# A change to a kernel

A Trainium2 kernel in raw Bass. Each change is traced through the code before it is run; then its result is given, and at the end why.

## The inputs

From the reference program:

~~~python
D_MODEL = 1024
BATCH = 1
SEQ = 512
DEPTH = 2
CHUNK = 64
Q_BLOCK = 128
N_MIXERS = 2
N_CONV_LAYERS = (DEPTH + 1) // 2
N_ATTN_LAYERS = DEPTH // 2
CONV_WIDTH = 31
N_HEADS = 8
HEAD_DIM = D_MODEL // N_HEADS // 2
V_DIM = 2 * HEAD_DIM
N_GROUPS = 4
EXPERTS_PER_GROUP = 8
N_EXPERTS = N_GROUPS * EXPERTS_PER_GROUP
TOP_K = 2
D_EXPERT = D_MODEL // 2
ROW_BLOCK = 256
EPS = 1e-6
kernel_name = "hybrid_conv_diffattn_hmoe"
_drawn_inputs = setup_inputs
def setup_inputs(seed: int = 0) -> dict:
    key = jax.random.key(seed)
    ks = iter(jax.random.split(key, 32))
    f32 = jnp.float32
    def nrm(shape, scale):
        return jax.random.normal(next(ks), shape, f32) * scale
    def gain(shape):
        return 1.0 + nrm(shape, 0.02)
    D, NC, NA = D_MODEL, N_CONV_LAYERS, N_ATTN_LAYERS
    return {
        "x": nrm((BATCH, SEQ, D), 1.0),
        "norm1_g": gain((DEPTH, D)),
        "norm2_g": gain((DEPTH, D)),
        "conv_w_in": nrm((NC, D, 2 * D), D ** -0.5),
        "conv_b_in": nrm((NC, 2 * D), 0.02),
        "conv_dw": nrm((NC, CONV_WIDTH, D), CONV_WIDTH ** -0.5),
        "conv_dw_b": nrm((NC, D), 0.02),
        "conv_ln_g": gain((NC, D)),
        "conv_ln_b": nrm((NC, D), 0.02),
        "conv_w_out": nrm((NC, D, D), D ** -0.5),
        "conv_b_out": nrm((NC, D), 0.02),
        "attn_w_qkv": nrm((NA, D, 3 * D), D ** -0.5),
        "attn_q_g": gain((NA, HEAD_DIM)),
        "attn_k_g": gain((NA, HEAD_DIM)),
        "attn_lq1": nrm((NA, HEAD_DIM), 0.1),
        "attn_lk1": nrm((NA, HEAD_DIM), 0.1),
        "attn_lq2": nrm((NA, HEAD_DIM), 0.1),
        "attn_lk2": nrm((NA, HEAD_DIM), 0.1),
        "attn_subln_g": gain((NA, V_DIM)),
        "attn_w_o": nrm((NA, D, D), D ** -0.5),
        "moe_w_grp": nrm((DEPTH, D, N_GROUPS), D ** -0.5),
        "moe_b_grp": nrm((DEPTH, N_GROUPS), 0.01),
        "moe_w_exp": nrm((DEPTH, D, N_EXPERTS), D ** -0.5),
        "moe_b_exp": nrm((DEPTH, N_EXPERTS), 0.01),
        "moe_w1": nrm((DEPTH, N_EXPERTS, D, D_EXPERT), D ** -0.5),
        "moe_w3": nrm((DEPTH, N_EXPERTS, D, D_EXPERT), D ** -0.5),
        "moe_w2": nrm((DEPTH, N_EXPERTS, D_EXPERT, D), D_EXPERT ** -0.5),
    }
def setup_inputs(seed=0):
    import zlib
    import numpy as np
    out = dict(_drawn_inputs(seed))
    spreads = {}
    factors = {'attn_q_g': 4.045,
     'attn_k_g': 3.078,
     'attn_lq1': 5.234,
     'attn_subln_g': 2.832,
     'moe_b_grp': 8.0,
     'moe_b_exp': 3.95}
    for name, (base, spread) in spreads.items():
        noise = np.random.default_rng([zlib.crc32(name.encode()), seed]).standard_normal(out[name].shape)
        drawn = base * np.exp(spread * noise) if base else spread * noise
        out[name] = __import__('jax').numpy.asarray(drawn.astype(out[name].dtype))
    for name, factor in factors.items():
        out[name] = (out[name] * factor).astype(out[name].dtype)
    return out
~~~

## The kernel

This version passes the check below. Parts that the changes do not touch are left out, as marked.

~~~python
import math
from contextlib import ExitStack
import concourse.bass as bass
from concourse import mybir
F32 = mybir.dt.float32
F16 = mybir.dt.float16
BF16 = mybir.dt.bfloat16
I32 = mybir.dt.int32
ALU = mybir.AluOpType
ACT = mybir.ActivationFunctionType
AX = mybir.AxisListType
P = 128
D = 1024
T = 512
NT = T // P
NC = D // P
# ... lines 17 to 25 left out
EXPERTS = GROUPS * PER_GROUP
D_EXPERT = 512
ROUTES = GROUPS + EXPERTS
SLOTS = 64
ASSIGN = 2 * T
OVER = (ASSIGN - 1) // (SLOTS + 1)
TILES = EXPERTS + OVER
STEPS = T // SLOTS - 1
RING = 6
UNIT = 4096
BIG = 3.0e38
# ... lines 37 to 43 stand in the diff
def trunk(nc, x, norm1_g, norm2_g, conv_w_in, conv_b_in, conv_dw, conv_dw_b, conv_ln_g, conv_ln_b,
          conv_w_out, conv_b_out, attn_w_qkv, attn_q_g, attn_k_g, attn_lq1, attn_lk1, attn_lq2,
          attn_lk2, attn_subln_g, attn_w_o, moe_w_grp, moe_b_grp, moe_w_exp, moe_b_exp, moe_w1,
          moe_w3, moe_w2, out):
    ctx = ExitStack()
    def sb(name, shape, dt=F32):
        return ctx.enter_context(nc.sbuf_tensor(name, shape, dt))
    def sem(name):
        return ctx.enter_context(nc.semaphore(name))
    with ctx:
        x_res = sb("x_res", [P, NT, D])
        hT = sb("hT", [P, NC, T])
        ring = sb("ring", [P, RING, UNIT])
        area1 = sb("area1", [P, UNIT])
        area2 = sb("area2", [P, UNIT])
        area3 = sb("area3", [P, UNIT])
        scratch = sb("scratch", [P, 5632])
# ... lines 61 to 64 left out
        iota_tile = sb("iota_tile", [P, TILES])
# ... lines 66 to 73 left out
        ones16 = sb("ones16", [P, P], F16)
        before16 = sb("before16", [P, P], F16)
        norm_g = sb("norm_g", [P, 2 * LAYERS, NC])
        w_route = sb("w_route", [P, LAYERS, NC, ROUTES])
        b_route = sb("b_route", [1, LAYERS, ROUTES])
        chan = sb("chan", [P, NC, TAPS + 5])
# ... lines 80 to 84 left out
        gain_sb = sb("gain_sb", [P, LAYERS, NC])
        ctl = sb("ctl", [1, 1 + OVER], I32)
        rows_in = sb("rows_in", [P, TILES], I32)
        rows_out = sb("rows_out", [P, TILES], I32)
        at_in = sb("at_in", [P, 2], I32)
        at_out = sb("at_out", [P, 2], I32)
        banks2 = [ctx.enter_context(nc.psum_tensor(f"banks{2 * i}_{2 * i + 1}", [P, 2, 512], F32)) for i in range(4)]
        bank = [banks2[i // 2][:, i % 2, :] for i in range(8)]
        xn_dram = [nc.dram_tensor(f"xn_dram{l}", [2 * T, D // 2], F32, kind="Internal").ap() for l in range(LAYERS)]
        y_dram = [nc.dram_tensor(f"y_dram{l}", [2 * ASSIGN, D // 2], F32, kind="Internal").ap() for l in range(LAYERS)]
        def small_at(a, n=1):
            return small[:, a:a + n]
        ssq, std, rstd = small_at(0, NT), small_at(4, NT), small_at(8, NT)
# ... lines 98 to 103 stand in the diff
        ssq_done, std_done, xn_done = sem("ssq_done"), sem("std_done"), sem("xn_done")
        xt_ready, xt_taken = sem("xt_ready"), sem("xt_taken")
        x_done = sem("x_done")
        chan_ready, chan_taken = sem("chan_ready"), sem("chan_taken")
        glu_ready, gate_done, u_done = sem("glu_ready"), sem("gate_done"), sem("u_done")
        tap_made, tap_added, conv_done, sq_done = sem("tap_made"), sem("tap_added"), sem("conv_done"), sem("sq_done")
        stats_ready, ln_var, ln_std, ln_x, ln_done = sem("stats_ready"), sem("ln_var"), sem("ln_std"), sem("ln_x"), sem("ln_done")
        mix_ready = sem("mix_ready")
        xn_stored, logits_ready, exp_in, exp_done = sem("xn_stored"), sem("logits_ready"), sem("exp_in"), sem("exp_done")
        picks_done, ranks_ready, hot_done, lists_ready, lists_done = (
            sem("picks_done"), sem("ranks_ready"), sem("hot_done"), sem("lists_ready"), sem("lists_done"))
        qk_ready, qk_sq, qk_ss, qk_root, qk_rec, qk_rs_ready, qk_scaled, qk_done = (
            sem("qk_ready"), sem("qk_sq"), sem("qk_ss"), sem("qk_root"), sem("qk_rec"), sem("qk_rs_ready"),
            sem("qk_scaled"), sem("qk_done"))
        v_ready, v_done = sem("v_ready"), sem("v_done")
        s_ready, m_done, p_done, a_done = sem("s_ready"), sem("m_done"), sem("p_done"), sem("a_done")
        aT_ready, aT_done, o_ready, o_done, o_sq = sem("aT_ready"), sem("aT_done"), sem("o_ready"), sem("o_done"), sem("o_sq")
        on_std, on_done, oT_ready, oT_done = sem("on_std"), sem("on_done"), sem("oT_ready"), sem("oT_done")
        lam_sum, lam_exp = sem("lam_sum"), sem("lam_exp")
        names = ("xT_ready", "xT_taken", "up_ready", "silu_done", "h_done", "hid_ready", "hid_taken", "y_ready", "y_taken")
        main = [{n: sem(f"{n}_main{l}") for n in names} for l in range(LAYERS)]
        over = [{n: sem(f"{n}_over{l}") for n in names} for l in range(LAYERS)]
        xe_loaded = [[sem(f"xe_loaded{l}_{s}") for s in range(2)] for l in range(LAYERS)]
        y_stored = [[sem(f"y_stored{l}_{s}") for s in range(2)] for l in range(LAYERS)]
        over_xe = [sem(f"over_xe{l}") for l in range(LAYERS)]
        over_y = [sem(f"over_y{l}") for l in range(LAYERS)]
        over_w = [sem(f"over_w{l}") for l in range(LAYERS)]
        over_w2 = [sem(f"over_w2{l}") for l in range(LAYERS)]
        at_copied = [sem(f"at_copied{l}") for l in range(LAYERS)]
        at_copied_over = [sem(f"at_copied_over{l}") for l in range(LAYERS)]
        moe_over = sem("moe_over")
        waits_alone = sem("waits_alone")
        y_loaded = [sem(f"y_loaded{t}") for t in range(NT)]
        out_stored = sem("out_stored")
        def alone(eng):
            eng.sem_inc(waits_alone, 1)
        block = ctx.enter_context(nc.Block())
        def unit(n):
            return ring[:, n % RING, :]
        def loaded(eng, n):
            eng.wait_ge(unit_loaded[n % RING], 32 * (n // RING + 1))
        def cols_dram(w, c0, width=512):
            v = w[:, c0:c0 + width].rearrange("(h p j) n -> h p j n", h=2, j=4)
            return [v[h] for h in range(2)]
# ... lines 148 to 150 left out
        def w_chunks(n):
            return unit(n).rearrange("p (c n) -> p c n", c=NC)
        xn = area1[:].rearrange("p (t f) -> p t f", t=NT)
        sq_ct = area1[:].rearrange("p (c t) -> p c t", c=NC)
        uT = area2[:].rearrange("p (c t) -> p c t", c=NC)
        chan_rows = area3[0:TAPS + 5, 0:D]
        b_out = area3[0:1, 3072:3072 + D]
        PAD = TAPS - 1
        u_buf = [scratch[:, b * (T + PAD):(b + 1) * (T + PAD)] for b in range(2)]
        base = 2 * (T + PAD)
        sg = [scratch[:, base + b * T:base + (b + 1) * T] for b in range(2)]
        tap = [scratch[:, base + (2 + b) * T:base + (3 + b) * T] for b in range(TAP_BUFS)]
        pacc = [scratch[:, base + (5 + b) * T:base + (6 + b) * T] for b in range(2)]
        acc2 = scratch[:, base + 7 * T:base + 8 * T]
        ln_mu = area3[:, 1024:1024 + T]
        ln_r = area3[:, 1024 + T:1024 + 2 * T]
        ln_t = area3[:, 1024 + 2 * T:1024 + 3 * T]
        xe = [scratch[:, s * 512:(s + 1) * 512] for s in range(2)]
        xeT = [scratch[:, 1024 + s * 512:1536 + s * 512].rearrange("p (j h k) -> p j h k", j=4, h=2) for s in range(2)]
        s_sb = [scratch[:, 2048 + s * 512:2560 + s * 512] for s in range(2)]
# ... lines 171 to 176 stand in the diff
        tmp = r2(384, NT * EXPERTS).rearrange("p (t e) -> p t e", t=NT)
        pick = [r2(512 + 128 * k, 128).rearrange("p (t e) -> p t e", t=NT) for k in range(2)]
        both = r2(768, 64).bitcast(F16).rearrange("p (t e) -> p t e", t=NT)
        rank = r2(896, 128).rearrange("p (t e) -> p t e", t=NT)
        count = r2(1024, EXPERTS)
# ... lines 182 to 189 left out
        v4 = lambda k: r2(1440 + NT * k, NT)
        v8 = lambda k: r2(1504 + 2 * NT * k, 2 * NT)
        over_cmp = r2(1600, OVER * EXPERTS)
        over_e = r2(2080, OVER + 1)
        list_f = r2(2100, TILES)
# ... lines 195 to 202 stand in the diff
        vh = [r.rearrange("p (b f) -> p b f", b=NT) for r in ring3[4:6]]
        oh = [r.rearrange("p (b f) -> p b f", b=NT) for r in ring3[6:8]]
        oT = area2[:].rearrange("p (h t) -> p h t", h=HEADS)
        qk_sqb = [area1[:, c * T:(c + 1) * T] for c in range(2)]
        qk_rs_wide = [area1[:, (4 + c) * T:(5 + c) * T] for c in range(2)]
        qk_g_sb = [area1[:, (2 + c) * T:(3 + c) * T] for c in range(2)]
        p_sb = [scratch[:, b * 1024:(b + 1) * 1024].rearrange("p (c k) -> p c k", c=2) for b in range(3)]
        a_sb = [scratch[:, 3072 + b * 512:3584 + b * 512] for b in range(2)]
        aT = [scratch[:, 4096 + b * 512:4608 + b * 512] for b in range(2)]
        junk = scratch[:, 4608:5632]
# ... lines 213 to 218 left out
        mx = scratch[:, 5120:5120 + 64].rearrange("p (i c) -> p i c", c=2)
        ps = scratch[:, 5184:5184 + 64].rearrange("p (i c) -> p i c", c=2)
        r1c = scratch[:, 5248:5248 + 32]
        o_ssq = scratch[:, 5280:5280 + 32]
        o_std = scratch[:, 5312:5312 + 32]
        o_r = scratch[:, 5344:5344 + 32]
        o_rn = scratch[:, 5376:5376 + 32]
        o_junk = scratch[:, 5408:5408 + P]
        qk_std = scratch[:, 5536:5536 + 4 * NT]
        qk_rs = scratch[:, 5552:5552 + 4 * NT]
# ... lines 229 to 236 left out
        def _(sp):
            def load_unit(dst, halves, done):
                for h in range(2):
                    sp.dma_start(dst[h], halves[h]).then_inc(done, 16)
            def chunk_halves(u):
                return [u[:, h * UNIT // 2:(h + 1) * UNIT // 2].rearrange("p (c n) -> p c n", c=4) for h in range(2)]
            def flat_halves(u):
                return [u[:, h * UNIT // 2:(h + 1) * UNIT // 2] for h in range(2)]
            def mix_unit(n, src):
                load_unit(chunk_halves(unit(n)), src, unit_loaded[n % RING])
            def moe_weights(l, freed, meanwhile):
                n0 = FIRST[l] + MIX_UNITS[l]
                w1v = moe_w1[l].rearrange("e (h p j) n -> e h p (j n)", h=2, j=4)
                w3v = moe_w3[l].rearrange("e (h p j) n -> e h p (j n)", h=2, j=4)
# ... lines 251 to 267 stand in the diff
                    e = sp.value_load(ctl[0:1, bass.ds(j + 1, 1)], min_val=0, max_val=EXPERTS - 1)
                    for k, w in enumerate(expert_units(e)):
                        load_unit(flat_halves(unit(n0 + MOE_UNITS + k)), w, over_w[l] if k < 2 else over_w2[l])
                with sp.If(n_over > 0):
                    sp.wait_ge(main[l]["y_ready"], EXPERTS - 1)
                    over_tile(0)
                meanwhile()
                with sp.If(n_over > 1):
                    with sp.Fori(1, n_over) as j:
                        sp.wait_ge(over[l]["y_ready"], j)
                        alone(sp)
                        over_tile(j)
            w_in, w_out = conv_w_in[0], conv_w_out[0]
            for t in range(NT):
                sp.dma_start(x_res[:, t, :], x[0, t * P:(t + 1) * P, :]).then_inc(x_loaded[t], 16)
                if t == 0:
                    sp.dma_start(norm_g[:, 0, :], norm1_g[0].rearrange("(h p j) -> p h j", h=2, j=4)).then_inc(gain_loaded, 16)
            mix_unit(0, cols_dram(w_in, 0))
            mix_unit(1, cols_dram(w_in, D))
            sp.dma_start(chan_rows[0:TAPS, :], conv_dw[0]).then_inc(params_loaded, 16)
            for r, vec in enumerate((conv_dw_b, conv_ln_g, conv_ln_b)):
                sp.dma_start(chan_rows[TAPS + r:TAPS + r + 1, :], vec).then_inc(params_loaded, 16)
            sp.dma_start(chan_rows[TAPS + 3:TAPS + 5, :], conv_b_in[0].rearrange("(r n) -> r n", r=2)).then_inc(params_loaded, 16)
            sp.dma_start(b_out, conv_b_out).then_inc(params_loaded, 16)
            mix_unit(2, cols_dram(w_in, 512))
            mix_unit(3, cols_dram(w_in, D + 512))
            for n in range(2):
                mix_unit(4 + n, rows_dram(w_out, n * 512))
            for n, g in ((1, norm2_g[0]), (2, norm1_g[1]), (3, norm2_g[1])):
                sp.dma_start(norm_g[:, n, :], g.rearrange("(h p j) -> p h j", h=2, j=4)).then_inc(route_loaded, 16)
            for s, (lo, vec) in enumerate(((0, attn_q_g), (64, attn_q_g), (0, attn_k_g), (64, attn_k_g))):
                sp.dma_start(qk_g[lo:lo + 64, s // 2:s // 2 + 1], vec[0].rearrange("(p o) -> p o", o=1)).then_inc(route_loaded, 16)
            sp.dma_start(sub_g[:], attn_subln_g[0].rearrange("(p o) -> p o", o=1)).then_inc(route_loaded, 16)
            for s, vec in enumerate((attn_lq1, attn_lk1, attn_lq2, attn_lk2)):
                sp.dma_start(lam_in[:, s, :], vec.to_broadcast([P, HEAD_DIM])).then_inc(route_loaded, 16)
            for l in range(LAYERS):
                for h in range(2):
                    rows = lambda w: w[l].rearrange("(h p j) n -> p h j n", h=2, j=4)[:, h]
                    sp.dma_start(w_route[:, l, 4 * h:4 * h + 4, 0:GROUPS], rows(moe_w_grp)).then_inc(route_loaded, 16)
                    sp.dma_start(w_route[:, l, 4 * h:4 * h + 4, GROUPS:ROUTES], rows(moe_w_exp)).then_inc(route_loaded, 16)
                sp.dma_start(b_route[:, l, 0:GROUPS], moe_b_grp[l:l + 1, :]).then_inc(route_loaded, 16)
                sp.dma_start(b_route[:, l, GROUPS:ROUTES], moe_b_exp[l:l + 1, :]).then_inc(route_loaded, 16)
            n0 = FIRST[1]
# ... lines 311 to 326 stand in the diff
            moe_weights(1, [(v_ready, 4), (qk_ready, 15), (qk_ready, 16), (v_ready, 8)] + [(mix_ready, 16)] * 2,
                        lambda: None)
            for t in range(NT):
                sp.wait_ge(x_done, 12 + t + 1)
                sp.dma_start(out[0, t * P:(t + 1) * P, :], x_res[:, t, :]).then_inc(out_stored, 16)
            sp.wait_ge(out_stored, 16 * NT)
        @block.gpsimd
        def _(pool):
# ... lines 335 to 354 left out
            link(g.iota(iota_tile[:], [[1, TILES]], base=0, channel_multiplier=0, allow_small_or_imprecise_dtypes=True))
# ... lines 356 to 366 left out
            for ct in range(NC):
# ... lines 368 to 373 left out
            def moe_rows(l):
                m, o = main[l], over[l]
                def gather(s, e, wait_at):
                    g.tensor_copy(at_in[:, s:s + 1], rows_in[:, bass.ds(e, 1)]).then_inc(at_copied[l], 1)
                    pool.wait_ge(at_copied[l], wait_at)
                    alone(pool)
                    g.indirect_dma_start(out=xe[s], out_offset=None, in_=xn_dram[l][:, :],
                                         in_offset=bass.IndirectOffsetOnAxis(ap=at_in[:, s:s + 1], axis=0),
                                         bounds_check=2 * T - 1, oob_is_err=False).then_inc(xe_loaded[l][s], 16)
                def scatter(s, e, wait_at):
                    g.tensor_copy(at_out[:, s:s + 1], rows_out[:, bass.ds(e, 1)]).then_inc(at_copied[l], 1)
                    pool.wait_ge(at_copied[l], wait_at)
                    pool.wait_ge(m["y_taken"], e + 1)
                    alone(pool)
                    g.indirect_dma_start(out=y_dram[l][:, :],
                                         out_offset=bass.IndirectOffsetOnAxis(ap=at_out[:, s:s + 1], axis=0),
                                         in_=y_sb[s], in_offset=None,
                                         bounds_check=2 * ASSIGN - 1, oob_is_err=False).then_inc(y_stored[l][s], 16)
                pool.wait_ge(lists_done, l + 1)
                pool.wait_ge(xn_stored, 16 * NT * (l + 1))
                for s in range(2):
                    link(g.memset(xe[s], 0.0))
# ... lines 396 to 425 stand in the diff
        @block.scalar
        def _(act):
            a = nc.scalar
            linked = [0]
            def link(ins):
# ... lines 431 to 447 left out
            def gate(ct):
                act.wait_ge(glu_ready, ct + 1)
# ... lines 450 to 452 left out
            for ct in range(NC):
# ... lines 454 to 456 left out
                for w in range(POOL_TAPS):
# ... lines 458 to 461 left out
                    a.activation(dst, u_buf[ct % 2][:, w:w + T], ACT.Copy, scale=chan[:, ct, w:w + 1]).then_inc(tap_made, 1)
                    if w == POOL_TAPS // 2 and ct + 1 < NC:
# ... lines 464 to 466 left out
            squares(NC - 1)
            act.wait_ge(ln_var, 1)
            a.activation(ln_r, ln_t, ACT.Sqrt, bias=eps[:]).then_inc(ln_std, 1)
            for ct in range(NC):
# ... lines 471 to 473 left out
            def route(l):
                n = N_MOE[l]
                for t in range(NT):
                    norm_stats(n, t)
                    act.wait_ge(xn_done, 4 * n + t + 1)
                    act.dma_start(xn_dram[l][2 * t * P:2 * (t + 1) * P, :].rearrange("(p h) f -> p h f", h=2),
                                  xn[:, t, :].rearrange("p (h f) -> p h f", h=2)).then_inc(xn_stored, 16)
# ... lines 481 to 484 left out
            def silu_of(sems, s, e1):
                act.wait_ge(sems["up_ready"], e1)
                a.activation(s_sb[s][SLOTS:P, :], bank[2 + s][0:SLOTS, :], ACT.Silu).then_inc(sems["silu_done"], 1)
            def take_y(sems, s, e1):
                act.wait_ge(sems["y_ready"], e1)
# ... lines 490 to 506 stand in the diff
                for s in range(2):
                    act.wait_ge(y_stored[l][s], 16 * (EXPERTS // 2))
                act.wait_ge(moe_over, l + 1)
                for t in range(NT):
                    act.dma_start(y_in[t], y_dram[l][4 * t * P:4 * (t + 1) * P, :].rearrange("(p r) f -> p (r f)", r=4)
# ... lines 512 to 584 left out
        def _(dve):
# ... lines 586 to 653 left out
            def add_mix(l):
                for t in range(NT):
                    for n in range(2):
                        k = 8 * l + 2 * t + n
                        dve.wait_ge(mix_ready, k + 1)
# ... lines 659 to 668 left out
            def route(l):
                bt = lambda ap, k: ap.unsqueeze(2).to_broadcast([P, ap.shape[1], k])
                dve.wait_ge(logits_ready, l + 1)
# ... lines 672 to 712 left out
                link(v.tensor_tensor(cmp_e, bt(count, STEPS), steps[:].unsqueeze(1).to_broadcast([P, EXPERTS, STEPS]), ALU.is_gt))
# ... lines 714 to 717 left out
                link(v.tensor_tensor(oc, tiles_inc[0:1, :].unsqueeze(1).to_broadcast([1, OVER, EXPERTS]),
                                     iota_tile[0:1, 0:OVER].unsqueeze(2).to_broadcast([1, OVER, EXPERTS]), ALU.is_le))
                link(v.tensor_reduce(over_e[0:1, 1:OVER + 1], oc, AX.X, ALU.add))
                link(v.tensor_copy(over_e[0:1, 0:1], tiles_inc[0:1, EXPERTS - 1:EXPERTS]))
                link(v.tensor_scalar(ctl[:], over_e[0:1, :], float(EXPERTS), None, ALU.min))
# ... lines 723 to 736 left out
                link(v.tensor_tensor(hot_slot, iota_slot[:].unsqueeze(1).to_broadcast([P, 2 * NT, P]), bt(v8(4), P), ALU.is_equal))
                link(v.tensor_tensor(hot_tile, iota_tile[:].unsqueeze(1).to_broadcast([P, 2 * NT, TILES]), bt(v8(5), TILES), ALU.is_equal))
                v.tensor_tensor(hot_tile, hot_tile, bt(assign1[:].rearrange("p k t -> p (k t)"), TILES), ALU.mult).then_inc(hot_done, 1)
                dve.wait_ge(lists_ready, l + 1)
                link(v.tensor_scalar(list_pad, bank[4][:, 256:256 + TILES], 0.0, FAR, ALU.is_equal, ALU.mult))
                link(v.tensor_scalar(list_f, bank[4][:, 256:256 + TILES], 2.0, half_m2[:], ALU.mult, ALU.add))
                link(v.tensor_tensor(rows_out[:], list_f, list_pad, ALU.add))
                link(v.tensor_scalar(list_i, rows_out[:], 1, 0x7FFFFFFE, ALU.logical_shift_right, ALU.bitwise_and))
                link(v.tensor_scalar(list_j, rows_out[:], 1, None, ALU.bitwise_and))
                v.tensor_tensor(rows_in[:], list_i, list_j, ALU.bitwise_or).then_inc(lists_done, 1)
            def take_xT(l, sems, s, e1):
                n = N_MOE[l]
                dve.wait_ge(sems["xT_ready"], e1)
                v.tensor_tensor(xeT[s].rearrange("p j h k -> p (j h) k"),
                                bank[s][:].rearrange("p (c k) -> p c k", k=SLOTS),
                                gain_jh[n], ALU.mult).then_inc(sems["xT_taken"], 1)
# ... lines 753 to 758 stand in the diff
            for l in range(LAYERS):
                n = N_MOE[l]
                g8 = gain_sb[:, l, :]
# ... lines 762 to 781 stand in the diff
                        if t >= 3:
                            take_hT(N_PRE[l + 1], t - 3)
                    dve.wait_ge(y_loaded[t], 16 * (l + 1))
                    for k in range(2):
                        ins = v.scalar_tensor_tensor(x_res[:, t, :], y_in[t][:, k * D:(k + 1) * D], gates[:, k, t:t + 1],
# ... lines 787 to 875 left out
        def _(pe):
# ... lines 877 to 905 left out
            for ct in range(NC):
# ... lines 907 to 914 left out
                last.then_inc(glu_ready, 1)
# ... lines 916 to 919 left out
            stats(NC - 1).then_inc(stats_ready, 1)
            def mix_out(l, n0, src, bias):
                for n in range(2):
                    loaded(pe, n0 + n)
                for t in range(NT):
                    for n in range(2):
# ... lines 926 to 929 left out
                        for c in range(NC):
                            if t == 0 and n == 0:
                                pe.wait_ge((ln_done, oT_done)[l], c + 1)
                            last = mm(dst[:], src[:, c, t * P:(t + 1) * P], w_chunks(n0 + n)[:, c, :],
                                      start=c == 0, stop=c == NC - 1 and not bias)
                        if bias:
                            last = mm(dst[:], ones[0:1, :], b_out[:, n * 512:(n + 1) * 512], start=False, stop=True)
                        last.then_inc(mix_ready, 1)
# ... lines 938 to 943 left out
            def logits(l, t):
# ... lines 945 to 948 left out
                for c in range(NC):
                    mm(dst, hT[:, c, t * P:(t + 1) * P], w_route[:, l, c, :], start=c == 0, stop=False)
                last = mm(dst, ones[0:1, :], b_route[:, l, :], start=False, stop=True)
                if t == NT - 1:
                    last.then_inc(logits_ready, 1)
            def route(l):
# ... lines 955 to 962 left out
                pe.wait_ge(hot_done, l + 1)
                for a in range(2 * NT):
                    last = mm(bank[4][:, 256:256 + TILES], hot_slot[:, a, :], hot_tile[:, a, :], start=a == 0, stop=a == 2 * NT - 1)
                last.then_inc(lists_ready, 1)
            def rows_T(sems, s):
# ... lines 968 to 976 stand in the diff
                        for q, w in ((0, w1c), (1, w3c)):
                            last = mm(bank[2 + s][q * SLOTS:(q + 1) * SLOTS, :], xeT[s][:, j, h, :], w[:, c, :],
                                      start=c == 0, stop=c == NC - 1)
                return last
            def hid_T(sems, s, e1):
                pe.wait_ge(sems["h_done"], e1)
                alone(pe)
                for j in range(4):
# ... lines 985 to 993 stand in the diff
                                  start=j == 0, stop=j == 3)
                return last
# ... lines 996 to 1022 stand in the diff
                    with pe.Fori(0, n_over) as j:
                        o = over[l]
# ... lines 1025 to 1034 stand in the diff
            experts(0)
            for t in range(NT):
                transpose_xn(N_PRE[1], t)
            n0 = FIRST[1]
            pe.wait_ge(xt_taken, 8 * (N_PRE[1] + 1))
            def qk_half(h, c, half):
                u = n0 + 3 * (h // 4) + c
# ... lines 1042 to 1045 left out
                for k in range(4 * half, 4 * half + 4):
                    last = mm(qk_bank[c][:], w_chunks(u)[:, k, (h % 4) * P:(h % 4 + 1) * P], hT[:, k, :], start=k == 0, stop=k == NC - 1)
# ... lines 1048 to 1065 left out
            def v_half(h, half):
                u = n0 + 3 * (h // 4) + 2
# ... lines 1068 to 1071 left out
                for t in (2 * half, 2 * half + 1):
                    for k in range(NC):
# ... lines 1074 to 1178 left out
~~~

## The check

Each version is built for the chip and then run in the instruction-level simulator with its race detector on. The run must end, and the outputs must be finite and agree with the reference within bounds. A version can fail by a data race, a semaphore race, a deadlock, NaN or inf, wrong values, a read of memory that it has not written, or a refusal by the build. The simulator fills memory that was never written with NaN and refuses most reads of bytes that still belong to an earlier tile. The race detector takes semaphore waits and drains, with what follows from them, as order. Queue order serves between TensorE's matmuls and transposes, except in the row-tile case below; on another engine it does not order a compute instruction's write after an earlier compute instruction's read, whatever the distance. It also counts as data races, when nothing orders them, two engines on one PSUM bank and 32-partition quadrant, reads included; two matmuls from different row tiles of one tiling mode into one bank and quadrant; and two Pool instructions in which different Q7 cores both read or both write the same 16 partitions, the cores being counted from each operand's start partition. A wait on an engine's compute instruction covers its earlier compute instructions. Most reads of SBUF or PSUM bytes last written under another tensor's name are refused, padding included.

## Change 1, to the kernel above

~~~diff
--- before.py
+++ after.py
@@ -37,7 +37,8 @@
 FAR = 1.0e6
 LAYERS = 2
 MIX_UNITS = (6, 8)
-MOE_UNITS = 3 * EXPERTS
+EXTRA = 2
+MOE_UNITS = 3 * (EXPERTS - 1)
 FIRST = (0, MIX_UNITS[0] + MOE_UNITS)
 ROUTE_LOADS = 16 * (12 + 6 * LAYERS)
 LAMBDA_INIT = 0.8 - 0.6 * math.exp(-0.3 * 1)
@@ -98,6 +99,7 @@
         consts_ready, params_loaded, x_loaded = sem("consts_ready"), sem("params_loaded"), [sem(f"x_loaded{t}") for t in range(NT)]
         gain_loaded, route_loaded = sem("gain_loaded"), sem("route_loaded")
         unit_loaded = [sem(f"unit_loaded{i}") for i in range(RING)]
+        extra_loaded = [sem(f"extra_loaded{k}") for k in range(3)]
         dve_chain, dve_taps = sem("dve_chain"), sem("dve_taps")
         act_chain = sem("act_chain")
         pool_chain = sem("pool_chain")
@@ -171,6 +173,7 @@
         h_sb = [scratch[0:SLOTS, 3072 + s * 512:3584 + s * 512] for s in range(2)]
         hidT = [scratch[:, 4096 + s * 256:4352 + s * 256].rearrange("p (j k) -> p j k", j=4) for s in range(2)]
         y_sb = [scratch[:, 4608 + s * 512:5120 + s * 512] for s in range(2)]
+        extra_units = (area3[:], hT[:].rearrange("p c t -> p (c t)"), area1[:])
         r2 = lambda a, n: area2[:, a:a + n]
         lg = r2(0, NT * ROUTES).rearrange("p (t r) -> p t r", t=NT)
         sel = r2(256, NT * EXPERTS).rearrange("p (t e) -> p t e", t=NT)
@@ -195,8 +198,8 @@
         list_pad = r2(2150, TILES)
         list_i = r2(2200, TILES).bitcast(I32)
         list_j = r2(2250, TILES).bitcast(I32)
-        hot_slot = area3[:, 0:NT * P].bitcast(F16).rearrange("p (k s) -> p k s", k=2 * NT)
-        hot_tile = area3[:, 1024:1024 + NT * TILES].bitcast(F16).rearrange("p (k s) -> p k s", k=2 * NT)
+        hot_slot = scratch[:, 2048:2048 + NT * P].bitcast(F16).rearrange("p (k s) -> p k s", k=2 * NT)
+        hot_tile = scratch[:, 3072:3072 + NT * TILES].bitcast(F16).rearrange("p (k s) -> p k s", k=2 * NT)
         y_in = [(area1, area2)[t // 2][:, (t % 2) * 2048:(t % 2 + 1) * 2048] for t in range(NT)]
         ring3 = [area3[:, b * T:(b + 1) * T] for b in range(8)]
         qT, kT = ring3[0:2], ring3[2:4]
@@ -251,17 +254,25 @@
                 w2v = moe_w2[l].rearrange("e (p h j) n -> e h p (j n)", h=2, j=2)
                 def expert_units(e):
                     return [[w[e, h] for h in range(2)] for w in (w1v, w3v, w2v)]
-                def load_expert_unit(i, s):
-                    src = expert_units(i * 2 + s // 3)[s % 3]
-                    load_unit(flat_halves(unit(n0 + s)), src, unit_loaded[(n0 + s) % RING])
-                for s in range(6):
-                    sp.wait_ge(*freed[s])
-                    load_expert_unit(0, s)
-                with sp.Fori(1, EXPERTS // 2) as i:
-                    for s in range(6):
-                        used = main[l]["up_ready" if s % 3 < 2 else "y_ready"]
-                        sp.wait_ge(used, i * 2 + (s // 3 - 1))
-                        load_expert_unit(i, s)
+                def load_expert(e, ring_place, freed):
+                    for k, src in enumerate(expert_units(e)):
+                        n = n0 + 3 * ring_place + k
+                        sp.wait_ge(*freed[k])
+                        load_unit(flat_halves(unit(n)), src, unit_loaded[n % RING])
+                def used(count):
+                    return [(main[l]["up_ready"], count)] * 2 + [(main[l]["y_ready"], count)]
+                load_expert(0, 0, freed[0:3])
+                load_expert(1, 1, freed[3:6])
+                extra_free = ((mix_ready, 8 * (l + 1)), (logits_ready, l + 1), (xn_stored, 16 * NT * (l + 1)))
+                for k, src in enumerate(expert_units(EXTRA)):
+                    sp.wait_ge(*extra_free[k])
+                    load_unit(flat_halves(extra_units[k]), src, extra_loaded[k])
+                load_expert(3, 2, used(1))
+                load_expert(4, 3, used(2))
+                with sp.Fori(2, EXPERTS // 2 - 1) as i:
+                    for s in range(2):
+                        load_expert(i * 2 + (s + 1), s, used(i * 2 + s))
+                load_expert(EXPERTS - 1, EXPERTS - 2, used(EXPERTS - 2))
                 sp.wait_ge(lists_done, l + 1)
                 n_over = sp.value_load(ctl[0:1, 0:1], min_val=0, max_val=OVER)
                 def over_tile(j):
@@ -311,16 +322,16 @@
             w_qkv, w_o = attn_w_qkv[0], attn_w_o[0]
             qkv_cols = (0, D, 2 * D, 512, D + 512, 2 * D + 512)
             done = main[0]
-            def last_qkv():
-                for n in range(3, 6):
+            def qkv_unit(n):
+                if n >= 3:
                     sp.wait_ge(done["up_ready" if n < 5 else "y_ready"], EXPERTS)
-                    mix_unit(n0 + n, cols_dram(w_qkv, qkv_cols[n]))
-            moe_weights(0, [(glu_ready, 4)] * 2 + [(glu_ready, 8)] * 2 + [(mix_ready, 8)] * 2, last_qkv)
+                mix_unit(n0 + n, cols_dram(w_qkv, qkv_cols[n]))
+            moe_weights(0, [(glu_ready, 4)] * 2 + [(glu_ready, 8)] * 2 + [(mix_ready, 8)] * 2, lambda: qkv_unit(3))
             sp.wait_ge(moe_over, 1)
             for t in range(NT):
                 sp.wait_ge(y_loaded[t], 16)
-            for n in range(3):
-                mix_unit(n0 + n, cols_dram(w_qkv, qkv_cols[n]))
+            for n in (0, 1, 2, 4, 5):
+                qkv_unit(n)
             sp.wait_ge(qk_ready, 8)
             for n in range(2):
                 mix_unit(n0 + 6 + n, rows_dram(w_o, n * 512))
@@ -396,30 +407,39 @@
                     gather(s, s, s + 1)
                 with pool.Fori(0, EXPERTS // 2 - 1) as i:
                     for s in range(2):
-                        scatter(s, i * 2 + s, i * 4 + (2 * s + 3))
                         pool.wait_ge(m["xT_ready"], i * 2 + (s + 1))
-                        gather(s, i * 2 + (s + 2), i * 4 + (2 * s + 4))
+                        gather(s, i * 2 + (s + 2), i * 4 + (2 * s + 3))
+                        scatter(s, i * 2 + s, i * 4 + (2 * s + 4))
+                def over_gather(j):
+                    g.tensor_copy(at_in[:, 0:1], rows_in[:, bass.ds(j + EXPERTS, 1)]).then_inc(at_copied_over[l], 1)
+                    pool.wait_ge(at_copied_over[l], j * 2 + 1)
+                    alone(pool)
+                    g.indirect_dma_start(out=xe[0], out_offset=None, in_=xn_dram[l][:, :],
+                                         in_offset=bass.IndirectOffsetOnAxis(ap=at_in[:, 0:1], axis=0),
+                                         bounds_check=2 * T - 1, oob_is_err=False).then_inc(over_xe[l], 16)
+                def over_scatter(j):
+                    g.tensor_copy(at_out[:, 0:1], rows_out[:, bass.ds(j + EXPERTS, 1)]).then_inc(at_copied_over[l], 1)
+                    pool.wait_ge(at_copied_over[l], j * 2 + 2)
+                    pool.wait_ge(o["y_taken"], j + 1)
+                    alone(pool)
+                    g.indirect_dma_start(out=y_dram[l][:, :],
+                                         out_offset=bass.IndirectOffsetOnAxis(ap=at_out[:, 0:1], axis=0),
+                                         in_=y_sb[0], in_offset=None,
+                                         bounds_check=2 * ASSIGN - 1, oob_is_err=False).then_inc(over_y[l], 16)
+                    pool.wait_ge(over_y[l], j * 16 + 16)
+                n_over = pool.value_load(ctl[0:1, 0:1], min_val=0, max_val=OVER)
+                with pool.If(n_over > 0):
+                    pool.wait_ge(m["xT_ready"], EXPERTS - 1)
+                    over_gather(0)
                 for s in range(2):
                     scatter(s, EXPERTS - 2 + s, 2 * EXPERTS - 2 + s + 1)
-                n_over = pool.value_load(ctl[0:1, 0:1], min_val=0, max_val=OVER)
                 with pool.If(n_over > 0):
-                    with pool.Fori(0, n_over) as j:
-                        pool.wait_ge(m["xT_ready"], EXPERTS)
-                        pool.wait_ge(y_stored[l][0], 16 * (EXPERTS // 2))
-                        g.tensor_copy(at_in[:, 0:1], rows_in[:, bass.ds(j + EXPERTS, 1)]).then_inc(at_copied_over[l], 1)
-                        g.tensor_copy(at_out[:, 0:1], rows_out[:, bass.ds(j + EXPERTS, 1)]).then_inc(at_copied_over[l], 1)
-                        pool.wait_ge(at_copied_over[l], j * 2 + 2)
-                        alone(pool)
-                        g.indirect_dma_start(out=xe[0], out_offset=None, in_=xn_dram[l][:, :],
-                                             in_offset=bass.IndirectOffsetOnAxis(ap=at_in[:, 0:1], axis=0),
-                                             bounds_check=2 * T - 1, oob_is_err=False).then_inc(over_xe[l], 16)
-                        pool.wait_ge(o["y_taken"], j + 1)
-                        alone(pool)
-                        g.indirect_dma_start(out=y_dram[l][:, :],
-                                             out_offset=bass.IndirectOffsetOnAxis(ap=at_out[:, 0:1], axis=0),
-                                             in_=y_sb[0], in_offset=None,
-                                             bounds_check=2 * ASSIGN - 1, oob_is_err=False).then_inc(over_y[l], 16)
-                        pool.wait_ge(over_y[l], j * 16 + 16)
+                    pool.wait_ge(y_stored[l][0], 16 * (EXPERTS // 2))
+                    over_scatter(0)
+                with pool.If(n_over > 1):
+                    with pool.Fori(1, n_over) as j:
+                        over_gather(j)
+                        over_scatter(j)
                 g.memset(step_count[:, 0:1], 0.0).then_inc(moe_over, 1)
             moe_rows(0)
             moe_rows(1)
@@ -490,17 +510,23 @@
                 a.activation(y_sb[s], bank[6 + s][:], ACT.Copy).then_inc(sems["y_taken"], 1)
             def experts(l):
                 m = main[l]
-                def pair(i, first):
-                    for s in range(2):
-                        silu_of(m, s, i * 2 + (s + 1))
-                        if not first:
-                            act.wait_ge(y_stored[l][s], i * 16)
-                        take_y(m, s, i * 2 + (s + 1))
-                pair(0, True)
-                with act.Fori(1, EXPERTS // 2) as i:
-                    pair(i, False)
+                def step(e, s, first=False):
+                    silu_of(m, s, e + 1)
+                    if not first:
+                        act.wait_ge(y_stored[l][1 - s], e * 8 - (16 - 8 * s))
+                    take_y(m, 1 - s, e)
+                silu_of(m, 0, 1)
+                step(1, 1, first=True)
+                step(2, 0, first=True)
+                with act.Fori(0, EXPERTS // 2 - 2) as i:
+                    for q in range(2):
+                        step(i * 2 + (3 + q), 1 - q)
+                step(EXPERTS - 1, 1)
+                act.wait_ge(y_stored[l][1], 8 * EXPERTS - 16)
+                take_y(m, 1, EXPERTS)
                 n_over = act.value_load(ctl[0:1, 0:1], min_val=0, max_val=OVER)
                 with act.If(n_over > 0):
+                    act.wait_ge(y_stored[l][0], 16 * (EXPERTS // 2))
                     with act.Fori(0, n_over) as j:
                         silu_of(over[l], 0, j + 1)
                         take_y(over[l], 0, j + 1)
@@ -753,6 +779,7 @@
             def hidden(sems, s, e1):
                 dve.wait_ge(sems["silu_done"], e1)
                 v.tensor_tensor(h_sb[s], s_sb[s][SLOTS:P, :], bank[2 + s][SLOTS:P, :], ALU.mult).then_inc(sems["h_done"], 1)
+            def take_hid(sems, s, e1):
                 dve.wait_ge(sems["hid_ready"], e1)
                 v.tensor_copy(hidT[s].rearrange("p j k -> p (j k)"), bank[4 + s][:, 0:256]).then_inc(sems["hid_taken"], 1)
             gain_jh = {}
@@ -762,20 +789,25 @@
                 gain_jh[n] = g8.unsqueeze(2).to_broadcast([P, NC, SLOTS])
             def experts(l):
                 m = main[l]
-                def pair(i, first, last):
-                    for s in range(2):
-                        if not (last and s == 1):
-                            take_xT(l, m, 1 - s, i * 2 + (s + 2))
-                        hidden(m, s, i * 2 + (s + 1))
+                def step(e, s):
+                    take_hid(m, 1 - s, e)
+                    take_xT(l, m, 1 - s, e + 2)
+                    hidden(m, s, e + 1)
                 take_xT(l, m, 0, 1)
+                take_xT(l, m, 1, 2)
+                hidden(m, 0, 1)
                 with dve.Fori(0, EXPERTS // 2 - 1) as i:
-                    pair(i, False, False)
-                pair(EXPERTS // 2 - 1, False, True)
+                    for q in range(2):
+                        step(i * 2 + (1 + q), 1 - q)
+                take_hid(m, 0, EXPERTS - 1)
+                hidden(m, 1, EXPERTS)
+                take_hid(m, 1, EXPERTS)
                 n_over = dve.value_load(ctl[0:1, 0:1], min_val=0, max_val=OVER)
                 with dve.If(n_over > 0):
                     with dve.Fori(0, n_over) as j:
                         take_xT(l, over[l], 0, j + 1)
                         hidden(over[l], 0, j + 1)
+                        take_hid(over[l], 0, j + 1)
                 for t in range(NT):
                     if l + 1 < LAYERS and t >= 2:
                         normalise(N_PRE[l + 1], t - 2)
@@ -968,9 +1000,9 @@
                 for j in range(4):
                     last = nc.tensor.transpose(bank[s][:, j * P:(j + 1) * P], xe[s][:, j:j + 509:4], ident[:])
                 last.then_inc(sems["xT_ready"], 1)
-            def up(sems, s, w1u, w3u, e1):
+            def up(sems, s, w1, w3, e1):
                 pe.wait_ge(sems["xT_taken"], e1)
-                w1c, w3c = w_chunks(w1u), w_chunks(w3u)
+                w1c, w3c = (w.rearrange("p (c n) -> p c n", c=NC) for w in (w1, w3))
                 for h in range(2):
                     for j in range(4):
                         c = 4 * h + j
@@ -985,9 +1017,9 @@
                     last = nc.tensor.transpose(bank[4 + s][:, j * SLOTS:(j + 1) * SLOTS], h_sb[s][:, j:j + 509:4],
                                                ident[0:SLOTS, 0:SLOTS])
                 last.then_inc(sems["hid_ready"], 1)
-            def down(sems, s, w2u, e1):
+            def down(sems, s, w2, e1):
                 pe.wait_ge(sems["hid_taken"], e1)
-                w2c = unit(w2u).rearrange("p (j n) -> p j n", j=4)
+                w2c = w2.rearrange("p (j n) -> p j n", j=4)
                 for j in range(4):
                     for q in range(2):
                         last = mm(bank[6 + s][q * SLOTS:(q + 1) * SLOTS, :], hidT[s][:, j, :], w2c[:, j, q * 512:(q + 1) * 512],
@@ -996,27 +1028,43 @@
             def experts(l):
                 m = main[l]
                 n0 = FIRST[l] + MIX_UNITS[l]
-                def pair(i, first, last_pair):
-                    for s in range(2):
-                        w1u, w3u, w2u = n0 + 3 * s, n0 + 3 * s + 1, n0 + 3 * s + 2
-                        pe.wait_ge(unit_loaded[w1u % RING], i * 32 + 32 * (w1u // RING + 1))
-                        pe.wait_ge(unit_loaded[w3u % RING], i * 32 + 32 * (w3u // RING + 1))
-                        up(m, s, w1u, w3u, i * 2 + (s + 1)).then_inc(m["up_ready"], 1)
-                        if not (last_pair and s == 1):
-                            nxt = 16 * s
-                            pe.wait_ge(xe_loaded[l][1 - s], i * 16 + (16 + nxt))
-                            rows_T(m, 1 - s)
-                        hid_T(m, s, i * 2 + (s + 1))
-                        pe.wait_ge(unit_loaded[w2u % RING], i * 32 + 32 * (w2u // RING + 1))
-                        if not first:
-                            pe.wait_ge(m["y_taken"], i * 2 + (s - 1))
-                        down(m, s, w2u, i * 2 + (s + 1)).then_inc(m["y_ready"], 1)
-                pe.wait_ge(xe_loaded[l][0], 16)
-                rows_T(m, 0)
-                pair(0, True, False)
-                with pe.Fori(1, EXPERTS // 2 - 1) as i:
-                    pair(i, False, False)
-                pair(EXPERTS // 2 - 1, False, True)
+                def up_step(e, s, weights):
+                    (w1, *w1_loaded), (w3, *w3_loaded), _ = weights
+                    pe.wait_ge(*w1_loaded)
+                    pe.wait_ge(*w3_loaded)
+                    up(m, s, w1, w3, e + 1).then_inc(m["up_ready"], 1)
+                def rows_step(e, s):
+                    pe.wait_ge(xe_loaded[l][s], e * 8 + (16 - 8 * s))
+                    rows_T(m, s)
+                def down_step(e, s, weights, first=False):
+                    w2, *w2_loaded = weights[2]
+                    pe.wait_ge(*w2_loaded)
+                    if not first:
+                        pe.wait_ge(m["y_taken"], e - 1)
+                    down(m, s, w2, e + 1).then_inc(m["y_ready"], 1)
+                def step(e, s, weights, before, first=False, last=False):
+                    up_step(e, s, weights)
+                    hid_T(m, 1 - s, e)
+                    if not last:
+                        rows_step(e + 1, 1 - s)
+                    down_step(e - 1, 1 - s, before, first)
+                def in_ring(place, i=0):
+                    units = [n0 + 3 * place + k for k in range(3)]
+                    return [(unit(n), unit_loaded[n % RING], i * 32 + 32 * (n // RING + 1)) for n in units]
+                extra = [(extra_units[k], extra_loaded[k], 32 * (l + 1)) for k in range(3)]
+                rows_step(0, 0)
+                rows_step(1, 1)
+                up_step(0, 0, in_ring(0))
+                step(1, 1, in_ring(1), in_ring(0), first=True)
+                step(2, 0, extra, in_ring(1), first=True)
+                step(3, 1, in_ring(2), extra)
+                with pe.Fori(0, EXPERTS // 2 - 3) as i:
+                    for q in range(2):
+                        step(i * 2 + (4 + q), q, in_ring(3 + q, i), in_ring(2 + q, i))
+                step(EXPERTS - 2, 0, in_ring(EXPERTS - 3), in_ring(EXPERTS - 4))
+                step(EXPERTS - 1, 1, in_ring(EXPERTS - 2), in_ring(EXPERTS - 3), last=True)
+                hid_T(m, 1, EXPERTS)
+                down_step(EXPERTS - 1, 1, in_ring(EXPERTS - 2))
                 n_over = pe.value_load(ctl[0:1, 0:1], min_val=0, max_val=OVER)
                 n1 = n0 + MOE_UNITS
                 with pe.If(n_over > 0):
@@ -1025,10 +1073,10 @@
                         pe.wait_ge(over_xe[l], j * 16 + 16)
                         rows_T(o, 0)
                         pe.wait_ge(over_w[l], j * 64 + 64)
-                        up(o, 0, n1, n1 + 1, j + 1).then_inc(o["up_ready"], 1)
+                        up(o, 0, unit(n1), unit(n1 + 1), j + 1).then_inc(o["up_ready"], 1)
                         hid_T(o, 0, j + 1)
                         pe.wait_ge(over_w2[l], j * 32 + 32)
-                        down(o, 0, n1 + 2, j + 1).then_inc(o["y_ready"], 1)
+                        down(o, 0, unit(n1 + 2), j + 1).then_inc(o["y_ready"], 1)
             mix_out(0, 4, uT, True)
             route(0)
             pe.wait_ge(lists_done, 1)
~~~

### Trace

1. The hunks, in order.
- Constants: `EXTRA = 2`, `MOE_UNITS = 93`, so `FIRST[1] = 99`.
- New semaphores `extra_loaded[0..2]`.
- `extra_units` = `area3`, `hT`, `area1`, each 4096 floats per partition.
- `hot_slot` moves to `scratch` 2048:2560 and `hot_tile` to 3072:3260 (`TILES` = 32 + 15 = 47).
- SP loads expert 2 into `extra_units` and the other 31 through the ring.
- SP: only qkv unit 3 loads early.
- Pool: gather before scatter; the first overflow gather moves before the last two scatters.
- ACT: `take_y` lags `silu_of` by one expert.
- DVE: `take_hid` is split from `hidden`.
- PE: `up` and `down` take APs; the new order is `up(e)`, `hid_T(e-1)`, `rows_T(e+1)`, `down(e-1)`.

2. Ring slots and counts, layer 0 (`n0 = 6`). Expert 0 takes units 6..8 (slots 0-2) and expert 1 takes 9..11 (slots 3-5), waited at 64. Expert e ≥ 3 has place e-1.
- Expert 3: units 12..14, PE waits 96.
- SP loop, i=2: expert 5 to slots 0-2, expert 6 to slots 3-5. i=14: experts 29 and 30.
- PE loop, i=0, q=1: expert 5, `in_ring(4, 0)` = unit 18, 128. At i=12 expert 29 waits 384 + 128 = 512, and unit 90 gives 32·16 = 512.
- Expert 31: place 30, unit 96, 544. Slot 0 has then had 1+1+1+13+1 = 17 loads, which is 544.
- Layer 1: `n0 = 107`, slot 5, wait 32·18 = 576. Slot 5 has units up to 95 (16 loads), then 101 and 107, which makes 18. Overflow loads count on `over_w` and `over_w2`. The numbers agree.

3. Is a ring slot overwritten while PE reads it? Expert 3 replaces expert 0 behind `used(1)`, and expert 4 replaces expert 1 behind `used(2)`. Expert 5 replaces expert 3 behind `used(4)`, and expert 31 replaces expert 29 behind `used(30)`. Each count is the replaced expert plus one. These waits also show that PE consumed the previous load on that semaphore, so two loads never share a count.

4. Overflow units. `n0 + 93` = 99..101 are slots 3-5, last used by expert 30 (place 29, units 93..95). `sp.wait_ge(main[l]["y_ready"], EXPERTS - 1)` is expert 30's `down`, which closes it. Layer 1: 200..202 are slots 2-4, the same as units 194..196 of expert 30.
- `qkv_unit(3)` is unit 102, slot 0, expert 31's w1, behind `up_ready` at 32.
- Units 99..101 wait for `moe_over`. Units 103 and 104 keep their `done` waits.

5. `area3` as `extra_units[0]`, behind `mix_ready` at `8 * (l + 1)`. In layer 0, `b_out` is last read by the matmul that raises `mix_ready`. The `ln_*` views are covered through `ln_done`, and `chan_rows` earlier still. In layer 1, `qT`, `kT`, `vh` and `oh` precede `oT_done`, which `mix_out` waits on. The routing one-hots have left `area3`. Attention's later writes follow `moe_over` and `y_loaded`, long after `up(2)`.

6. `hT` behind `logits_ready`. The last logits matmul carries the increment and covers the earlier PE reads. `area1` is behind `xn_stored` at 64·(l+1). Does that cover PE's transposes of `xn`? The stores wait only on `xn_done`, but SP has already waited on `logits_ready` at k=1. The logits read `hT`, which comes from those transposes. SP's order k = 0, 1, 2 closes it. `take_hT` and the `y_in` loads later rewrite these buffers after `moe_over`.

7. `hot_slot` and `hot_tile` now alias `s_sb[0]` and `h_sb[0]`.
- Earlier users (among them `sg[1]`, the `tap` buffers, `p_sb[2]`, `a_sb[0]`) feed `mix_ready`, then `logits_ready`, which DVE's `route` waits on.
- PE reads them up to `lists_ready`. `silu_of` follows `up_ready`, later in PE's stream.
- Layer 1's writes follow `y_loaded`. Everything is under the name `scratch`.

8. Pool counts on `at_copied`.
- The prologue reaches 2. At i=0 the waits are 3, 4, 5, 6; at i=14 the last is 62; the tail waits 63 and 64.
- `gather(s, e+2)` waits for `xT_ready` at e+1. That shows `rows_T(e)` read `xe[s]`, and that the earlier gather, which read `at_in[:, s]`, finished.
- Is `at_out[:, s]` rewritten while scatter e-2 still reads it? For scatter(0, 2), Pool has waited only `xT_ready` ≥ 3 on the PE side. PE raises that in `step(1)`, before `down(0)`, so it says nothing about scatter 0.
- Between the two copies Pool runs gather(1, 3), scatter(1, 1) and gather(0, 4). These wait on `y_taken` ≥ 2, `xT_ready` ≥ 3 and `at_copied`.
- `y_taken` = 2 is `take_y` of expert 1 in `step(2, 0, first=True)`, which has no `y_stored` wait. No printed line ties the copy to scatter 0's completion.

9. Was this ordered before the change? The old scatter(0, 2) followed scatter(1, 1) with `y_taken` ≥ 2 and `xT_ready` ≥ 2. ACT's `y_stored[0]` wait came only before `y_taken` = 3. The old order therefore had the same waits around this copy, and the kernel with it passes. The Trainium skill, "DMA: Bandwidth & Descriptors", states that Q7 cores build the descriptors for Pool-issued DMAs. It does not say when the offsets count as read. The change adds no new exposure at `at_out` in the main loop, so attention goes to the pairs whose waits changed.

10. The moved overflow gather. `over_gather(0)` waits for `xT_ready` at 31, which is `rows_T` of expert 30 on `xe[0]`. That also covers gather 30's read of `at_in[:, 0]`. For j ≥ 1, `over_y` at 16·j closes both buffers. `at_copied_over` runs 1, 2, 3, 4. `over_scatter(0)` follows `y_stored[l][0]` at 256.

11. ACT. In `step(3, 1)` the wait on `y_stored[0]` is 24 - 8 = 16 before taking expert 2. In `step(4, 0)` it is 16 on `y_stored[1]`. `step(31, 1)` waits 240 for expert 30, with 15 earlier scatters. The tail waits 240 on slot 1. The overflow `take_y` into `y_sb[0]` has the new wait at 256.

12. PSUM banks.
- `bank[s]`: `rows_T(e+1)` follows `up(e)`, which waited `xT_taken` ≥ e+1, so the read for e-1 is done.
- `bank[2+s]`: `up(e)` follows `hid_T(e-2)`, which waited `h_done` ≥ e-1. ACT and DVE are separated by `silu_done`.
- `bank[4+s]`: `hid_T(e-1)` follows `down(e-3)` and its `hid_taken` wait.
- `bank[6+s]`: `y_taken` ≥ e-1 covers expert e-2. Overflow `down` into `bank[6]` follows `down(31)`, which waited for 30, while expert 30's copy is count 31. PE's overflow `hid_T` waits on `h_done`, which follows ACT's overflow silu and so covers ACT's earlier `take_y`.

13. SBUF reuse on DVE and ACT.
- `take_xT(e+1)` rewrites `xeT[1-s]`, read by `up(e-1)`. The `take_hid` just before it waits for `hid_T(e-1)`, which is later on PE.
- `h_sb[s]` for e follows `silu_done`, hence `up(e)`, which is after `hid_T(e-2)`.
- `s_sb[s]` is closed the same way.
- `hidT` for e-1 follows `hid_ready`, which is after `down(e-3)`.

14. Can it deadlock? `rows_T(e+1)` needs gather e+1. Pool issues it after scatter e-2's predecessor e-3+1 = e-2 is still pending: the order is gather e+1, then scatter e-1, so only scatter e-2 precedes it. That needs `take_y(e-2)`, which follows `silu(e-1)` and `down(e-2)`, both from `step(e-1)`. Expert 3's load needs `y_ready` = 1 only for w2, raised in `step(1)`. No cycle forms.

15. Weighing. Counts agree on the first, middle and last trips, and each new aliasing has a closing wait. The `at_out` copy of steps 8 and 9 has no printed closing wait, but its waits are unchanged. The riskiest new access is the load into `area1` against PE's reads of `xn`, closed by `sp.wait_ge(*extra_free[k])` on `logits_ready` at k=1, before it in SP's order. The forecast is a pass.

Verdict before the run: it passes the check (chance of passing: 77 in 100).

### Result

The version failed with a data race.

~~~text
RaceCondition: Single-core race (core 0)
WRITE(at_out) without proper synchronization with prior op READ(at_out) that updates y_stored0_1 to 240, but this WRITE only waited on y_stored0_1 >= 224.
Prior Instruction I-924 :  PL DMACopy out=[dt.float32@y_dram0_set:[[512, 2048], [1, 512]]] in=[dt.float32@scratch_set+5120:[[5632, 128], [1, 512]], dt.int32@at_out_set+1:[[2, 128], [1, 1]], R[Pool_val_2047_922]] queue=qPoolDynamic mode=Copy oob_is_err=False cce_op=AluOpType.bypass single_packet=False ant_dge_precooked=False  update:S[y_stored0_1]+=16
Current Instruction I-954 :  PL TensorCopy out=[dt.int32@at_out_set+1:[[2, 128], [1, 1]]] in=[dt.int32@rows_out_set+31:[[47, 128], [1, 1]]]  update:S[at_copied0]++1
~~~

## Trying a fix

The copy of `rows_out` column 31 rewrites `at_out[:, 1]` while scatter 29, the fifteenth on `y_stored0_1` (to 240), may still read its offsets. Before that copy Pool has only scatter 30's `y_taken` ≥ 31. ACT's `step(30, 0)` gives 224; its 240 wait precedes `y_taken` = 32, which Pool awaits after the copy. Formerly gather 31 followed scatter 29 on the queue, and `y_taken` ≥ 31 implied `rows_T(31)`, so the ring ordered scatter 29's read. The line `gather(s, i * 2 + (s + 2), i * 4 + (2 * s + 3))`, now ahead of `scatter`, removed this. Earlier scatters keep such cover through `rows_step(e + 1, 1 - s)`; the last step has none. A repair must finish scatter e-2 before the copy. Moving `y_taken` first serves every trip and the tail.

~~~diff
--- before.py
+++ after.py
@@ -393,7 +393,7 @@
                                          bounds_check=2 * T - 1, oob_is_err=False).then_inc(xe_loaded[l][s], 16)
                 def scatter(s, e, wait_at):
+                    pool.wait_ge(m["y_taken"], e + 1)
                     g.tensor_copy(at_out[:, s:s + 1], rows_out[:, bass.ds(e, 1)]).then_inc(at_copied[l], 1)
                     pool.wait_ge(at_copied[l], wait_at)
-                    pool.wait_ge(m["y_taken"], e + 1)
                     alone(pool)
                     g.indirect_dma_start(out=y_dram[l][:, :],
~~~

For every e ≥ 2, ACT waits for scatter e-2 on `y_stored` before raising `y_taken` to e+1; for expert 31 that wait is 240. The copy now follows it. No count changes, and the same wait already stood before each scatter, so no new cycle forms. A register-valued wait before a copy already occurs with `xT_ready`. The remaining risk is a second fault in the overflow or layer 1, which the first report could hide. Chance of passing: 86 in 100.

The patched version passed the check.

The patched version passes, never run on a chip; the check reported no second fault, but whether its inputs give any overflow tile is not printed. It cures the fault: `y_taken` = 32 follows ACT's wait for 240. Loop copies, already covered by queue order, give up their overlap with the `y_taken` wait. "must finish scatter e-2" is too strong as a demand for a new wait on every trip: the loop copies were already covered by queue order, so an order on that read in the tail alone was another place.

## Why change 1 failed

The rule is the message's: a write must be ordered after the DMA read of those bytes. Before the change queue order, together with the wait that covered gather 31, gave it. The Trainium skill, "DMA: Bandwidth & Descriptors", says that within one queue of one engine a later descriptor's completion means an earlier one has finished reading. The patch orders the copy through the scatter's own semaphore instead. Whether the unpatched copy does harm on a chip is unsettled.

The trace in hindsight. Step 8 found the buffer and wrote "No printed line ties the copy to scatter 0's completion." For the offset read a tie was printed: `y_taken` ≥ 2 follows `down(1)`, which follows `rows_step(3, 1)`, and gather 3 is issued after scatter 0. Step 9 then argued "The old order therefore had the same waits around this copy, and the kernel with it passes." The waits were not the same: step 8 has `xT_ready` ≥ 3 and step 9 has `xT_ready` ≥ 2. Neither step asked which gather stands behind `y_taken`, or where that gather is on the queue. Step 15 repeated "its waits are unchanged", and its "has no printed closing wait" missed the tie that covers the offset read.

No step ran the tail `scatter(s, EXPERTS - 2 + s, ...)` for `at_out`, and step 9 limited its claim to "the main loop". Pool's DMA order at i=14 is gather 30, scatter 28, gather 31, scatter 29, so the tie that covers scatter 0 has no counterpart for scatter 29. Step 11 already held the deciding number, "The tail waits 240 on slot 1", but did not ask when that wait reaches Pool. Step 14's middle sentence is garbled, though its conclusion of no cycle holds.

To carry over. When DMAs on one queue are reordered, check each rewrite of bytes that a DMA reads, offsets included, against the DMA that last read them, including in the tail after a loop. Unchanged wait values can cover different DMAs once the issue order changes.
